# A change to a kernel

A Trainium2 kernel in Tile for eight cores. Each change is traced through the code before it is run; then its result is given, and at the end why.

## The inputs

From the reference program:

~~~python
D_MODEL = 1024
BATCH = 1
SEQ = 1024
DEPTH = 2
D_BRANCH = D_MODEL
S5_GROUP = 16
S5_GROUPS = D_BRANCH // S5_GROUP
S5_STATE = 64
S5_DT_MIN = 1e-3
S5_DT_MAX = 1e-1
POOL_WINDOWS = (2, 4, 8, 16)
POOL_GROUP = D_BRANCH // len(POOL_WINDOWS)
CONV_EXPAND = 2
D_CONV = CONV_EXPAND * D_MODEL
CONV_WIDTH = 3
N_EVEN = (DEPTH + 1) // 2
N_ODD = DEPTH // 2
RMS_EPS = 1e-6
kernel_name = "hybrid_s5_pool_shortconv_trunk"
~~~

The reference program's inputs, by name, type and shape, before any split over the cores:

~~~text
x: bfloat16 [1, 1024, 1024]
norm_g: bfloat16 [2, 1024]
final_g: bfloat16 [1024]
ev_w_in: bfloat16 [1, 1024, 4096]
ev_w_out: bfloat16 [1, 2048, 1024]
s5_a_re: bfloat16 [1, 64, 64]
s5_a_im: bfloat16 [1, 64, 64]
s5_log_dt: bfloat16 [1, 64]
s5_b_re: bfloat16 [1, 64, 64, 16]
s5_b_im: bfloat16 [1, 64, 64, 16]
s5_c_re: bfloat16 [1, 64, 16, 64]
s5_c_im: bfloat16 [1, 64, 16, 64]
s5_d: bfloat16 [1, 1024]
s5_w_glu: bfloat16 [1, 1024, 2048]
s5_b_glu: bfloat16 [1, 2048]
pool_w: bfloat16 [1, 4, 256, 256]
pool_scale: bfloat16 [1, 1024]
sc_w_in: bfloat16 [1, 1024, 8192]
sc_conv_w: bfloat16 [1, 3, 2048]
sc_conv_b: bfloat16 [1, 2048]
sc_w_out: bfloat16 [1, 2048, 1024]
~~~

## The kernel

This version passes the check below. Parts that the changes do not touch are left out, as marked.

~~~python
import math
import numpy as np
import concourse.bass as bass
from concourse import mybir
ACT = mybir.ActivationFunctionType
ALU = mybir.AluOpType
F32 = mybir.dt.float32
BF16 = mybir.dt.bfloat16
G = [list(range(8))]
SH = ("core_a", "core_b", "hbm")
MAGIC = 12582912.0
TWO_PI = 6.283185
T = 8
C = 128
def input_shard_spec():
    return {
        "s5_a_re": (None, SH, None),
        "s5_a_im": (None, SH, None),
        "s5_log_dt": (None, SH),
        "s5_b_re": (None, SH, None, None),
        "s5_b_im": (None, SH, None, None),
        "s5_c_re": (None, SH, None, None),
# ... lines 23 to 27 left out
    }
def _consts(nc):
    ident = np.eye(128, dtype=np.float32)
    f = np.zeros((128, 9 * 4 + C + 32), np.float32)
# ... lines 32 to 52 left out
def kernel(tc, ins, outs):
    nc = tc.nc
    out = outs[0]
    V, S, P, PE = nc.vector, nc.scalar, nc.gpsimd, nc.tensor
    SP = nc.sync
    def gate(dma, on):
        tc.add_manual_dep(
            dma.ins, on.ins.name,
            mybir.DependencyInfo(mybir.DependencyClass.Sync, mybir.DependencyReason.DATA),
            reason="prefetch order",
        )
    k_ident, k_consts, k_windows = _consts(nc)
    pid = nc.partition_id()
    with tc.sbuf_pool(name="keep", bufs=1) as kp, tc.manual_schedule():
        xo = kp.tile([128, 1024], BF16, name="xo")
        SP.dma_start(out=xo[:], in_=ins["x"][0][bass.ds(pid * 128, 128), :])
        vr1 = kp.tile([12, 128], BF16, name="vr1")
        vr2 = kp.tile([26, 128], BF16, name="vr2")
        ld = kp.tile([4, 2], BF16, name="ld")
        identf = kp.tile([128, 256], F32, name="identf")
        S.dma_start(out=identf[:], in_=k_ident[:, :])
        S.dma_start(out=vr1[4:8, :], in_=ins["s5_a_re"][0].rearrange("(q g) p -> q (g p)", g=2))
        S.dma_start(out=vr1[8:12, :], in_=ins["s5_a_im"][0].rearrange("(q g) p -> q (g p)", g=2))
        g0 = kp.tile([128, 1024], BF16, name="g0")
        SP.dma_start(out=g0[:], in_=ins["norm_g"][0:1, :].to_broadcast([128, 1024]))
        SP.dma_start(out=ld[:], in_=ins["s5_log_dt"][0].rearrange("(q g) -> q g", g=2))
        kc = kp.tile([128, 36 + C + 32], F32, name="kc")
        P.dma_start(out=kc[:], in_=k_consts[:, :])
        bri = kp.tile([128, 2, 4, 16], BF16, name="bri")
        cri = kp.tile([128, 2, 2, 64], BF16, name="cri")
        w_in = kp.tile([128, 4, 8, 128], BF16, name="w_in")
        def load_w_in(o):
            return SP.dma_start(
                out=w_in[:, o],
                in_=ins["ev_w_in"][0][:, bass.ds(pid * 128 + o * 1024, 128)].rearrange("(k p) n -> p k n", p=128))
# ... lines 88 to 93 left out
        w_glu = kp.tile([128, 8, 2048], BF16, name="w_glu")
        w_pool = kp.tile([128, 8, 256], BF16, name="w_pool")
        w_out = kp.tile([128, 16, 1024], BF16, name="w_out")
        w_sc = kp.tile([128, 8, 4, 256], BF16, name="w_sc")
        wtab = kp.tile([128, 20], F32, name="wtab")
        xr = kp.tile([128, 2, 512], BF16, name="xr")
        g1 = kp.tile([128, 512], BF16, name="g1")
        fg = kp.tile([128, 512], BF16, name="fg")
        hT = kp.tile([128, 2, 8, 512], BF16, name="hT")
        hTo = kp.tile([128, 2, 512], BF16, name="hTo")
        gas = kp.tile([128, 8, 128], BF16, name="gas")
        gar = kp.tile([128, 8, 128], BF16, name="gar")
        gds = kp.tile([128, 8, 2, 128], BF16, name="gds")
        gdr = kp.tile([128, 8, 2, 128], BF16, name="gdr")
        ys = kp.tile([128, 8, 128], BF16, name="ys")
        yr = kp.tile([128, 8, 128], BF16, name="yr")
        ident = kp.tile([128, 128], BF16, name="ident")
        VA = kp.tile([128, 12], F32, name="VA")
        VB = kp.tile([128, 26], F32, name="VB")
        VH = kp.tile([128, 8], F32, name="VH")
        junk = kp.tile([128, 1024], BF16, name="junk")
        ss = kp.tile([128, 8], F32, name="ss")
        rstd = kp.tile([128, 8], F32, name="rstd")
        rin = kp.tile([128, 4], F32, name="rin")
        mhalf = kp.tile([128, 1], F32, name="mhalf")
        hpi = kp.tile([128, 1], F32, name="hpi")
        h1 = kp.tile([128, 2, 512], F32, name="h1")
        pairm = identf[:, 128:256]
        hT1 = hT[:].rearrange("p a r f -> p (a r f)").rearrange("p (j r f) -> p j r f", j=4, r=8)
        hT2 = hT[:].rearrange("p h r f -> p h (r f)").rearrange("p h (a r f) -> p h a r f", a=2, r=8)
        def hT_rhs(k, th):
            return hT1[:, k // 2, th * 4 : th * 4 + 4, (k % 2) * 128 : (k % 2) * 128 + 128]
        with tc.psum_pool(name="ps", bufs=1) as ps, tc.sbuf_pool(name="s5", bufs=1) as sp:
            bt = sp.tile([128, 2, 8, 4, 32], BF16, name="bt")
            D = sp.tile([128, 2, 9, 4, 32], BF16, name="D")
            KL = sp.tile([128, 8, 32], BF16, name="KL")
            dg = sp.tile([128, 32], BF16, name="dg")
            sv = sp.tile([128, 2, 4, C], BF16, name="sv")
            decay = sp.tile([128, 4, C], F32, name="decay")
            def clear_half(t_):
                for g in range(2):
                    P.memset(t_[64 * g : 64 * g + 64, :, :, :, 16 - 16 * g : 32 - 16 * g].rearrange("p r k q h -> p (r k q) h"), 0.0)
            with tc.collective(replica_groups=G, shared_outs=[hT[:]], sems=4) as cc:
# ... lines 137 to 139 left out
                xs = sp.tile([128, 1024], BF16, name="xs", tag="xs")
# ... lines 141 to 144 left out
                vps = ps.tile([128, 12], BF16, name="vps", tag="wa", bufs=1)
# ... lines 146 to 149 left out
                dt_ = sp.tile([128, 4], F32, name="dt_")
                S.activation(out=dt_[:], in_=VA[:, 0:4], func=ACT.Exp)
                AR, AI = VA[:, 4:8], VA[:, 8:12]
                tps = []
                for j in range(4):
                    xq = slice(256 * j, 256 * j + 256)
                    V.scalar_tensor_tensor(out=xs[:, xq], in0=xo[:, xq], scalar=rstd[:, 0:1], in1=g0[:, xq], op0=ALU.mult, op1=ALU.mult)
                    tp = ps.tile([128, 2, 128], BF16, name="tp%d" % j, tag="by"[j % 2], bufs=2)
# ... lines 158 to 162 left out
                    if j == 1:
                        ldr = sp.tile([128, 4], F32, name="ldr")
                        V.tensor_tensor(out=ldr[:], in0=AR, in1=dt_[:], op=ALU.mult)
                        phi = sp.tile([128, 4], F32, name="phi")
                        V.scalar_tensor_tensor(out=phi[:], in0=AI, scalar=1.0 / (2 * math.pi), in1=dt_[:], op0=ALU.mult, op1=ALU.mult)
                        kk = kc[:, 0:36].rearrange("p (k q) -> p k q", q=4)
                        ek = sp.tile([128, 9, 4], F32, name="ek")
                        V.tensor_tensor(out=ek[:], in0=kk, in1=ldr[:].unsqueeze(1).to_broadcast([128, 9, 4]), op=ALU.mult)
                        S.activation(out=ek[:], in_=ek[:], func=ACT.Exp)
                        ph = sp.tile([128, 36], F32, name="ph")
                        rn = sp.tile([128, 36], F32, name="rn")
# ... lines 174 to 177 left out
                cps = ps.tile([128, 2, 128], BF16, name="cps", tag="wb", bufs=1)
# ... lines 179 to 189 left out
                pabs = sp.tile([128, 36], F32, name="pabs")
                sc = sp.tile([128, 2, 9, 4], F32, name="sc")
# ... lines 192 to 194 left out
                cm = sp.tile([128, 3, 4, 16], BF16, name="cm")
# ... lines 196 to 198 left out
                t4 = sp.tile([128, 8, 4], F32, name="t4")
# ... lines 200 to 203 left out
                chp = sp.tile([128, 4, C], F32, name="chp")
                cha = sp.tile([128, 4, C], F32, name="cha", tag="xd")
                chr_ = sp.tile([128, 4, C], F32, name="chr_", tag="xe")
                V.tensor_tensor(out=chp[:], in0=kc[:, 36 : 36 + C].unsqueeze(1).to_broadcast([128, 4, C]),
                                in1=ph[:, 32:36].unsqueeze(2).to_broadcast([128, 4, C]), op=ALU.mult)
                L = sp.tile([128, 2, 9, 4], F32, name="L")
                V.tensor_tensor(out=L[:, 0], in0=ek[:], in1=sc[:, 1], op=ALU.mult)
                V.tensor_tensor(out=L[:, 1], in0=ek[:], in1=sc[:, 0], op=ALU.mult)
                Lx = sp.tile([128, 2, 9, 4, 16], BF16, name="Lx")
# ... lines 213 to 224 left out
                b4 = sp.tile([128, 4, 4, 16], F32, name="b4")
                bb = sp.tile([128, 2, 4, 16], BF16, name="bb")
# ... lines 227 to 232 left out
                def powers(dst, kn, br_, bi_, nbr):
                    lre, lim = Lx[:, 0, 0:kn], Lx[:, 1, 0:kn]
                    bre = br_.unsqueeze(1).to_broadcast([128, kn, 4, 16])
                    bim = bi_.unsqueeze(1).to_broadcast([128, kn, 4, 16])
                    p = [sp.tile([128, kn, 4, 16], BF16, name="bp%d" % i, tag="bp%d" % i) for i in range(4)]
                    V.tensor_tensor(out=p[0][:], in0=lre, in1=bre, op=ALU.mult)
                    V.tensor_tensor(out=p[1][:], in0=lim, in1=bim, op=ALU.mult)
                    V.tensor_tensor(out=p[2][:], in0=lre, in1=bim, op=ALU.mult)
                    for g in range(2):
                        pr = slice(64 * g, 64 * g + 64)
                        V.tensor_tensor(out=dst[pr, 0, :, :, 16 * g : 16 * g + 16], in0=p[0][pr], in1=p[1][pr], op=ALU.subtract)
                    if nbr is not None:
                        bre = nbr.unsqueeze(1).to_broadcast([128, kn, 4, 16])
                    V.tensor_tensor(out=p[3][:], in0=lim, in1=bre, op=ALU.mult)
                    for g in range(2):
                        pr = slice(64 * g, 64 * g + 64)
                        V.tensor_tensor(out=dst[pr, 1, :, :, 16 * g : 16 * g + 16], in0=p[3][pr], in1=p[2][pr],
                                        op=ALU.add if nbr is None else ALU.subtract)
                powers(bt, 8, bb[:, 0], bb[:, 1], None)
                V.tensor_scalar(out=chr_[:], in0=chp[:], scalar1=MAGIC, scalar2=MAGIC, op0=ALU.add, op1=ALU.subtract)
                V.tensor_tensor(out=chp[:], in0=chp[:], in1=chr_[:], op=ALU.subtract)
                trig = sp.tile([128, 2, 4, C], BF16, name="trig")
# ... lines 255 to 258 left out
                for j in range(4):
                    cc.wait_inc(cc.sems[j], incs[j], acquire=[hT1[:, j]])
            for o in (1, 3):
                gate(load_w_in(o), trig1)
# ... lines 263 to 271 left out
            for k in range(4):
                d = SP.dma_start(out=w_glu[:, 2 * k : 2 * k + 2, :],
                                 in_=ins["s5_w_glu"][0][k * 256 : k * 256 + 256, :].rearrange("(k p) n -> p k n", p=128))
            SP.dma_start(out=w_pool[:], in_=ins["pool_w"][0].rearrange("g (k p) n -> p (g k) n", p=128))
            def proj(tiles, o, ks):
                for k in ks:
                    for th in range(2):
                        PE.matmul(out=tiles[th][:].rearrange("p (r f) -> p r f", r=4), lhsT=w_in[:, o, k, :], rhs=hT_rhs(k, th),
                                  start=(k == 0), stop=(k == 7))
            def pair(nm, tag):
                return [ps.tile([128, 512], F32, name="%s%d" % (nm, th), tag=tag, bufs=2) for th in range(2)]
            lo, hi = range(4), range(4, 8)
            wrm = ps.tile([128, 512], F32, name="wrm", tag="wa", bufs=1)
            for i in range(9):
                PE.matmul(out=wrm[:], lhsT=ident[:], rhs=g0[:, 0:512], start=True, stop=True)
            vps2 = ps.tile([128, 26], BF16, name="vps2", tag="wb", bufs=1)
            WBp = [ps.tile([128, 8, 128], BF16, name="WBp%d" % r, tag=("wa", "wb")[r], bufs=1) for r in range(2)]
            WB = sp.tile([128, 2, 8, 128], BF16, name="WB")
            u = sp.tile([128, 1024], BF16, name="u")
# ... lines 291 to 300 left out
            proj(ua, 0, range(4, 6))
            proj(ub_, 2, range(4, 6))
            for r in range(2):
                for k in range(8):
                    PE.transpose(out=WBp[r][:, k, :], in_=bt[:, r, k].rearrange("p q f -> p (q f)"), identity=ident[:])
                (S.copy if r else V.tensor_copy)(out=WB[:, r], in_=WBp[r][:])
            proj(ua, 0, range(6, 8))
            S.copy(out=u[:, 0:512], in_=ua[0][:])
            V.tensor_copy(out=u[:, 512:1024], in_=ua[1][:])
            V.tensor_scalar(out=dg[:], in0=kc[:, 36 + C :], scalar1=VB[:, 16:17], scalar2=None, op0=ALU.mult)
            proj(ub_, 2, range(6, 8))
            V.tensor_scalar(out=cm[:, 2], in0=cm[:, 0], scalar1=-1.0, scalar2=None, op0=ALU.mult)
            powers(D, 9, cm[:, 0], cm[:, 1], cm[:, 2])
            W = [ps.tile([128, 2, 512], F32, name="W%d" % i, tag=("wa", "wb")[i], bufs=1) for i in range(2)]
            Wb = sp.tile([128, 2, 4, C], BF16, name="Wb", tag="xs")
            for r in range(2):
# ... lines 317 to 321 left out
                V.tensor_copy(out=Wb[:, r, 2:4], in_=W[1][:, :, r * C : r * C + C])
            S.copy(out=decay[:, :, 1:C], in_=ek[:, 8, :].unsqueeze(2).to_broadcast([128, 4, C - 1]))
            klp = ps.tile([128, 8, 32], F32, name="klp", tag="b", bufs=2)
# ... lines 325 to 332 left out
            N = 1024
            ub = sp.tile([128, 16 + N], F32, name="ub", tag="xc")
            pa = sp.tile([128, 16 + N], F32, name="pa", tag="xa")
            pb = sp.tile([128, 16 + N], F32, name="pb", tag="xb")
            for t_ in (ub, pa, pb):
                P.memset(t_[:, 0:16], 0.0)
            wre, wim = Wb[:, 0], Wb[:, 1]
            m = [sp.tile([128, 4, C], BF16, name="m%d" % i, tag="bp%d" % i) for i in range(4)]
            vr = sp.tile([128, 2, 4, C], BF16, name="vr", tag="xd")
            rr = sp.tile([128, 2, 4, C], BF16, name="rr", tag="xe")
# ... lines 343 to 352 left out
            for th in range(2):
                S.copy(out=ub[:, 16 + th * 512 : 528 + th * 512], in_=ub_[th][:])
# ... lines 355 to 361 left out
            V.tensor_tensor(out=sv[:, 1, :, 1:C], in0=m[2][:, :, 0:e], in1=m[3][:, :, 0:e], op=ALU.add)
            def gates(o, view):
                gm = pair("gm%d" % o, "b")
                proj(gm, o, range(8))
                for th in range(2):
                    S.activation(out=view[:, :, th * 64 : th * 64 + 64],
                                 in_=gm[th][:].rearrange("p (s f) -> p s f", s=8), func=ACT.Silu)
            gma = pair("gma", "b")
            proj(gma, 1, lo)
            yp = [ps.tile([128, 4, C], F32, name="yp%d" % b, tag="y", bufs=2) for b in range(2)]
# ... lines 372 to 378 left out
            V.scalar_tensor_tensor(out=pb[:, 16:], in0=pa[:, 14 : 14 + N], scalar=wtab[:, 1:2], in1=pa[:, 16:], op0=ALU.mult, op1=ALU.add)
# ... lines 380 to 397 left out
            proj(gma, 1, hi)
            for th in range(2):
                S.activation(out=gas[:, :, th * 64 : th * 64 + 64],
                             in_=gma[th][:].rearrange("p (s f) -> p s f", s=8), func=ACT.Silu)
            gal = V.tensor_scalar(out=gas[:], in0=gas[:], scalar1=0.5, scalar2=None, op0=ALU.mult)
            gates(3, gds[:, :, 0, :])
            gdl = V.tensor_scalar(out=gds[:, :, 0, :], in0=gds[:, :, 0, :], scalar1=VB[:, 17:18], scalar2=None, op0=ALU.mult)
            def load_w_out(k):
                return SP.dma_start(out=w_out[:, 4 * k : 4 * k + 4, :],
                                    in_=ins["ev_w_out"][0][512 * k : 512 * k + 512, :].rearrange("(k p) n -> p k n", p=128))
            def load_w_sc(o):
                return SP.dma_start(
                    out=w_sc[:, :, o, :],
                    in_=ins["sc_w_in"][0][:, bass.ds(pid * 256 + o * 2048, 256)].rearrange("(k p) n -> p k n", p=128))
            with tc.collective(replica_groups=G, shared_outs=[gar[:], yr[:], gdr[:]], sems=3) as cc:
                incs, trg = [], []
                for i, (d_, s_) in enumerate(((yr, ys), (gar, gas), (gdr, gds))):
# ... lines 415 to 417 left out
                for i, d_ in enumerate((yr, gar, gdr)):
                    cc.wait_inc(cc.sems[i], incs[i], acquire=[d_[:]])
            load_w_out(2)
            gate(load_w_out(3), gal)
# ... lines 422 to 432 left out
        psx = tc.psum_pool(name="psm", bufs=1)
        with tc.sbuf_pool(name="l1", bufs=1) as lp:
            w_so = lp.tile([128, 16, 1024], BF16, name="w_so")
            fs = lp.tile([128, 2, 512], BF16, name="fs")
            halves = (slice(0, 256), slice(256, 512))
            def square(src, i):
                for a in range(2):
                    S.activation(out=junk[:, halves[a]], in_=src[:, halves[a]], func=ACT.Square, accum_out=ss[:, 2 * i + a : 2 * i + a + 1])
            def pair_mean(ps, i, tag, bufs):
                sq = ps.tile([128, 1], F32, name="sq%d" % i, tag=tag, bufs=bufs)
                for a in range(2):
                    PE.matmul(out=sq[:], lhsT=pairm, rhs=ss[:, 2 * i + a : 2 * i + a + 1], start=(a == 0), stop=(a == 1))
                V.tensor_scalar(out=rin[:, i : i + 1], in0=sq[:], scalar1=1e-6, scalar2=None, op0=ALU.add)
                P.tensor_tensor(out=rstd[:, 1 + i : 2 + i], in0=rin[:, i : i + 1], in1=mhalf[:], op=ALU.pow)
            def scale(src, i, gvec, dst):
                for a in range(2):
                    V.scalar_tensor_tensor(out=dst[:, halves[a]], in0=src[:, halves[a]], scalar=rstd[:, 1 + i : 2 + i],
                                           in1=gvec[:, halves[a]], op0=ALU.mult, op1=ALU.mult)
            def residual(dst, psum, res):
                for a in range(2):
                    V.tensor_tensor(out=dst[:, halves[a]], in0=psum[:, halves[a]], in1=res[:, halves[a]], op=ALU.add)
            with psx as ps, tc.sbuf_pool(name="mid", bufs=1) as sp:
                yab = sp.tile([128, 16, 128], BF16, name="yab")
                xs = sp.tile([128, 2, 512], BF16, name="xs")
                op = [ps.tile([128, 512], F32, name="op%d" % h, tag="op%d" % h, bufs=1) for h in range(2)]
                with tc.collective(replica_groups=G, shared_outs=[hT[:]], sems=3) as cc:
                    for ot in range(8):
                        gp = ps.tile([128, 2, 128], F32, name="gp", tag="gp", bufs=2)
# ... lines 461 to 464 left out
                        sg = sp.tile([128, 128], F32, name="sg", tag="sg", bufs=3)
                        S.activation(out=sg[:], in_=gp[:, 1, :], func=ACT.Tanh, bias=VH[:, ot : ot + 1], scale=0.5)
                        t1 = sp.tile([128, 128], F32, name="t1", tag="t1", bufs=3)
# ... lines 468 to 472 left out
                        pp = ps.tile([128, 4, 128], F32, name="pp", tag="pp", bufs=2)
# ... lines 474 to 478 left out
                        V.tensor_tensor(out=yab[:, 8 + 4 * hf : 12 + 4 * hf, :], in0=pp[:], in1=gdr[:, 4 * hf : 4 * hf + 4, 0, :], op=ALU.mult)
                    def oproj(h, k, first, last):
                        for n in range(2):
                            PE.matmul(out=op[h][64 * n : 64 * n + 64, :], lhsT=yab[:, k, h * 64 : h * 64 + 64],
                                      rhs=w_out[:, k, n * 512 : n * 512 + 512], start=first, stop=last)
                    def transposes(h):
                        tp = [ps.tile([128, 2, 128], BF16, name="tp%d" % a, tag="pp", bufs=2) for a in range(2)]
                        for c in range(4):
                            PE.transpose(out=tp[c // 2][:, c % 2, :], in_=xs[:, h, c * 128 : c * 128 + 128], identity=ident[:])
                        S.copy(out=hTo[:, h, 0:256], in_=tp[0][:].rearrange("p k f -> p (k f)"))
                        return V.tensor_copy(out=hTo[:, h, 256:512], in_=tp[1][:].rearrange("p k f -> p (k f)"))
                    def gather(h, a=None):
                        if a is None:
                            return cc.remote_dma_broadcast_einops(
                                hT2[:, h], hTo[:, h].rearrange("p (a f) -> p a f", a=2), remote_sem=cc.sems[2], repeat="R p a f -> S p a R f")
                        return cc.remote_dma_broadcast_einops(
                            hT2[:, h, a], hTo[:, h, 256 * a : 256 * a + 256], remote_sem=cc.sems[a], repeat="R p f -> S p R f")
# ... lines 496 to 508 left out
                    for k in order[12:]:
# ... lines 510 to 512 left out
                    wrm = ps.tile([128, 512], F32, name="wrm2", tag="gp", bufs=2)
                    def warm(n):
                        for i in range(n):
                            PE.matmul(out=wrm[:], lhsT=ident[:], rhs=g0[:, 0:512], start=True, stop=True)
                    warm(4)
                    pair_mean(ps, 1, "sq", 1)
                    scale(h1[:, 1], 1, g1, xs[:, 1])
                    e1 = transposes(1)
                    i1 = gather(1)
                    for a in range(2):
                        cc.wait_inc(cc.sems[a], i0[a], acquire=[hT2[:, 0, a]])
                    cc.wait_inc(cc.sems[2], i1, acquire=[hT[:, 1]])
                for o in (3, 1):
                    gate(load_w_sc(o), e0)
# ... lines 527 to 530 left out
            with tc.psum_pool(name="ps3", bufs=1) as ps, tc.sbuf_pool(name="p4", bufs=1) as sp:
                y2s = sp.tile([128, 2, 2, 8, 64], BF16, name="y2s")
                y2r = sp.tile([128, 2, 2, 8, 64], BF16, name="y2r")
                fr = w_glu[:, 0:4, :].rearrange("p (h a) f -> p h (a f)", h=2)
                vv = [sp.tile([128, 2 + 1024], BF16, name="v%d" % ct) for ct in range(2)]
                for ct in range(2):
                    V.memset(vv[ct][:, 0:2], 0.0)
                fo = [ps.tile([128, 512], F32, name="fo%d" % h, tag="fo%d" % h, bufs=1) for h in range(2)]
                def conv_block(th, ct, hook=(None, None)):
                    v = vv[ct]
                    pt = {}
                    for o in (0, 2, 3, 1):
                        p_ = ps.tile([128, 512], F32, name="p%d" % o, tag="pt", bufs=5)
                        for i, k in enumerate((0, 1, 4, 5, 2, 3, 6, 7)):
                            n, c = k // 4, k % 4
                            PE.matmul(out=p_[:].rearrange("p (r f) -> p r f", r=8), lhsT=w_sc[:, k, o, ct * 128 : ct * 128 + 128],
                                      rhs=hT2[:, th, c // 2, :, (c % 2) * 128 + n * 64 : (c % 2) * 128 + n * 64 + 64], start=(i == 0), stop=(i == 7))
                        pt[o] = p_
                        if o == hook[0]:
                            hook[1]()
                    xin = sp.tile([128, 512], BF16, name="xin", tag="xin", bufs=2)
                    S.copy(out=xin[:], in_=pt[0][:])
                    b0 = 2 + th * 512
                    V.tensor_tensor(out=v[:, b0 : b0 + 512], in0=pt[2][:], in1=xin[:], op=ALU.mult)
                    sg = sp.tile([128, 512], BF16, name="sgl", tag="sgl", bufs=2)
                    S.activation(out=sg[:], in_=pt[3][:], func=ACT.Silu)
                    c0 = sp.tile([128, 512], BF16, name="c0", tag="c0", bufs=2)
                    c1 = sp.tile([128, 512], BF16, name="c1", tag="c1", bufs=2)
                    V.tensor_scalar(out=c0[:], in0=v[:, b0 : b0 + 512], scalar1=VB[:, 22 + ct : 23 + ct], scalar2=VB[:, 24 + ct : 25 + ct], op0=ALU.mult, op1=ALU.add)
                    V.scalar_tensor_tensor(out=c1[:], in0=v[:, b0 - 1 : b0 + 511], scalar=VB[:, 20 + ct : 21 + ct], in1=c0[:], op0=ALU.mult, op1=ALU.add)
                    V.scalar_tensor_tensor(out=c0[:], in0=v[:, b0 - 2 : b0 + 510], scalar=VB[:, 18 + ct : 19 + ct], in1=c1[:], op0=ALU.mult, op1=ALU.add)
                    V.tensor_tensor(out=c0[:], in0=c0[:], in1=sg[:], op=ALU.mult)
                    V.tensor_tensor(out=y2s[:, th, ct].rearrange("p s f -> p (s f)"), in0=pt[1][:], in1=c0[:], op=ALU.mult)
                def out_proj(th, ct):
                    for r in range(8):
                        for n in range(2):
                            PE.matmul(out=fo[th][64 * n : 64 * n + 64, :], lhsT=y2r[:, th, ct, r, :], rhs=w_so[:, 2 * r + ct, n * 512 : n * 512 + 512],
                                      start=(ct == 0 and r == 0), stop=(ct == 1 and r == 7))
                with tc.collective(replica_groups=G, shared_outs=[y2r[:], fr], sems=6) as cc:
                    incs = {}
                    def send(th, ct):
                        i = 2 * th + ct
                        incs[i] = cc.remote_dma_broadcast_einops(
                            y2r[:, th, ct], y2s[:, th, ct], remote_sem=cc.sems[i], rearrange="R p S f -> S p R f")
                    def recv(th, ct):
                        i = 2 * th + ct
                        cc.wait_inc(cc.sems[i], incs[i], acquire=[y2r[:, th, ct]])
                    def finish(th):
                        residual(h1[:, th], fo[th], h1[:, th])
                        square(h1[:, th], 2 + th)
                    def finish2(th):
                        pair_mean(ps, 2 + th, "sq", 1)
                        scale(h1[:, th], 2 + th, fg, fs[:, th])
                        incs[4 + th] = cc.remote_dma_broadcast_einops(
                            fr[:, th].rearrange("p (r f) -> p r f", r=8), fs[:, th], remote_sem=cc.sems[4 + th], repeat="R p f -> S p R f")
                    def store(th):
                        cc.wait_inc(cc.sems[4 + th], incs[4 + th], acquire=[fr[:, th]])
                        for n in range(2):
                            SP.dma_start(out=out[0][th * 512 : th * 512 + 512, n * 512 : n * 512 + 512].rearrange("(r t) f -> t r f", t=64),
                                         in_=fr[64 * n : 64 * n + 64, th].rearrange("p (r f) -> p r f", r=8))
                    conv_block(0, 0)
# ... lines 592 to 601 left out
                    conv_block(1, 1, (0, lambda: finish2(0)))
# ... lines 603 to 612 left out
~~~

## The check

Each version is built for the chip and then run in the instruction-level simulator with its race detector on. The run must end, and the outputs must be finite and agree with the reference within bounds. A version can fail by a data race, a semaphore race, a deadlock, NaN or inf, wrong values, a read of memory that it has not written, or a refusal by the build. The simulator fills memory that was never written with NaN and refuses most reads of bytes that still belong to an earlier tile. Tile gives a tile its slot at its first write; tiles of one tag take their slots in the order in which the code first writes them, while other ready work may be reordered; a deadlock over slots is found when the kernel is built.

## Change 1, to the kernel above

~~~diff
--- before.py
+++ after.py
@@ -204,7 +204,7 @@
                 chp = sp.tile([128, 4, C], F32, name="chp")
                 cha = sp.tile([128, 4, C], F32, name="cha", tag="xd")
                 chr_ = sp.tile([128, 4, C], F32, name="chr_", tag="xe")
-                V.tensor_tensor(out=chp[:], in0=kc[:, 36 : 36 + C].unsqueeze(1).to_broadcast([128, 4, C]),
+                P.tensor_tensor(out=chp[:], in0=kc[:, 36 : 36 + C].unsqueeze(1).to_broadcast([128, 4, C]),
                                 in1=ph[:, 32:36].unsqueeze(2).to_broadcast([128, 4, C]), op=ALU.mult)
                 L = sp.tile([128, 2, 9, 4], F32, name="L")
                 V.tensor_tensor(out=L[:, 0], in0=ek[:], in1=sc[:, 1], op=ALU.mult)
@@ -230,27 +230,32 @@
                 V.tensor_tensor(out=b4[:, 3], in0=fim, in1=bri[:, 0], op=ALU.mult)
                 V.tensor_tensor(out=bb[:, 0], in0=b4[:, 0], in1=b4[:, 1], op=ALU.subtract)
                 V.tensor_tensor(out=bb[:, 1], in0=b4[:, 2], in1=b4[:, 3], op=ALU.add)
-                def powers(dst, kn, br_, bi_, nbr):
+                def products(kn, br_, bi_, nbr, eng, nm):
                     lre, lim = Lx[:, 0, 0:kn], Lx[:, 1, 0:kn]
-                    bre = br_.unsqueeze(1).to_broadcast([128, kn, 4, 16])
-                    bim = bi_.unsqueeze(1).to_broadcast([128, kn, 4, 16])
-                    p = [sp.tile([128, kn, 4, 16], BF16, name="bp%d" % i, tag="bp%d" % i) for i in range(4)]
-                    V.tensor_tensor(out=p[0][:], in0=lre, in1=bre, op=ALU.mult)
-                    V.tensor_tensor(out=p[1][:], in0=lim, in1=bim, op=ALU.mult)
-                    V.tensor_tensor(out=p[2][:], in0=lre, in1=bim, op=ALU.mult)
+                    bre, bim, nre = (b_.unsqueeze(1).to_broadcast([128, kn, 4, 16]) for b_ in (br_, bi_, nbr))
+                    def prod(i, a, b):
+                        p_ = sp.tile([128, kn, 4, 16], BF16, name=nm + str(i), tag=nm + str(i))
+                        eng.tensor_tensor(out=p_[:], in0=a, in1=b, op=ALU.mult)
+                        return p_
+                    return prod, lre, lim, bre, bim, nre
+                def spread(dst, r, a, b, op, eng):
                     for g in range(2):
                         pr = slice(64 * g, 64 * g + 64)
-                        V.tensor_tensor(out=dst[pr, 0, :, :, 16 * g : 16 * g + 16], in0=p[0][pr], in1=p[1][pr], op=ALU.subtract)
-                    if nbr is not None:
-                        bre = nbr.unsqueeze(1).to_broadcast([128, kn, 4, 16])
-                    V.tensor_tensor(out=p[3][:], in0=lim, in1=bre, op=ALU.mult)
-                    for g in range(2):
-                        pr = slice(64 * g, 64 * g + 64)
-                        V.tensor_tensor(out=dst[pr, 1, :, :, 16 * g : 16 * g + 16], in0=p[3][pr], in1=p[2][pr],
-                                        op=ALU.add if nbr is None else ALU.subtract)
-                powers(bt, 8, bb[:, 0], bb[:, 1], None)
+                        eng.tensor_tensor(out=dst[pr, r, :, :, 16 * g : 16 * g + 16], in0=a[pr], in1=b[pr], op=op)
+                P.tensor_scalar(out=cm[:, 2], in0=cm[:, 0], scalar1=-1.0, scalar2=None, op0=ALU.mult)
+                prod, lre, lim, bre, bim, nre = products(9, cm[:, 0], cm[:, 1], cm[:, 2], P, "dp")
+                dp2 = prod(2, lre, bim)
+                dp3 = prod(3, lim, nre)
+                prod, lre, lim, bre, bim, _ = products(8, bb[:, 0], bb[:, 1], bb[:, 0], V, "bp")
+                bp0 = prod(0, lre, bre)
+                bp1 = prod(1, lim, bim)
+                bp2 = prod(2, lre, bim)
+                spread(bt, 0, bp0, bp1, ALU.subtract, V)
+                bp3 = prod(3, lim, bre)
+                spread(bt, 1, bp2, bp3, ALU.add, V)
                 V.tensor_scalar(out=chr_[:], in0=chp[:], scalar1=MAGIC, scalar2=MAGIC, op0=ALU.add, op1=ALU.subtract)
-                V.tensor_tensor(out=chp[:], in0=chp[:], in1=chr_[:], op=ALU.subtract)
+                P.tensor_tensor(out=chp[:], in0=chp[:], in1=chr_[:], op=ALU.subtract)
+                spread(D, 1, dp3, dp2, ALU.subtract, P)
                 trig = sp.tile([128, 2, 4, C], BF16, name="trig")
                 sinT, cosT = trig[:, 0], trig[:, 1]
                 S.activation(out=cha[:], in_=chp[:], func=ACT.Abs)
@@ -258,8 +263,6 @@
                 S.activation(out=sinT, in_=chp[:], func=ACT.Sin, scale=TWO_PI)
                 for j in range(4):
                     cc.wait_inc(cc.sems[j], incs[j], acquire=[hT1[:, j]])
-            for o in (1, 3):
-                gate(load_w_in(o), trig1)
             for i, (d_, s_) in enumerate((
                 (vr2[0:16, :], ins["s5_b_glu"][0].rearrange("(k p) -> k p", p=128)),
                 (vr2[16:17, :], ins["s5_d"][:, :]),
@@ -269,6 +272,8 @@
                 (wtab[:], k_windows[bass.ds(pid, 1), :, :].rearrange("o p n -> (o p) n")),
             )):
                 SP.dma_start(out=d_, in_=s_)
+            for o in (1, 3):
+                gate(load_w_in(o), trig1)
             for k in range(4):
                 d = SP.dma_start(out=w_glu[:, 2 * k : 2 * k + 2, :],
                                  in_=ins["s5_w_glu"][0][k * 256 : k * 256 + 256, :].rearrange("(k p) n -> p k n", p=128))
@@ -282,7 +287,7 @@
                 return [ps.tile([128, 512], F32, name="%s%d" % (nm, th), tag=tag, bufs=2) for th in range(2)]
             lo, hi = range(4), range(4, 8)
             wrm = ps.tile([128, 512], F32, name="wrm", tag="wa", bufs=1)
-            for i in range(9):
+            for i in range(4):
                 PE.matmul(out=wrm[:], lhsT=ident[:], rhs=g0[:, 0:512], start=True, stop=True)
             vps2 = ps.tile([128, 26], BF16, name="vps2", tag="wb", bufs=1)
             WBp = [ps.tile([128, 8, 128], BF16, name="WBp%d" % r, tag=("wa", "wb")[r], bufs=1) for r in range(2)]
@@ -298,19 +303,26 @@
             PE.transpose(out=vps2[:], in_=vr2[:], identity=ident[0:26, 0:26])
             S.copy(out=VB[:], in_=vps2[:])
             S.activation(out=VH[:], in_=vps2[:, 8:16], func=ACT.Copy, scale=0.5)
-            proj(ua, 0, range(4, 6))
-            proj(ub_, 2, range(4, 6))
+            proj(ua, 0, range(4, 8))
             for r in range(2):
                 for k in range(8):
                     PE.transpose(out=WBp[r][:, k, :], in_=bt[:, r, k].rearrange("p q f -> p (q f)"), identity=ident[:])
-                (S.copy if r else V.tensor_copy)(out=WB[:, r], in_=WBp[r][:])
-            proj(ua, 0, range(6, 8))
-            S.copy(out=u[:, 0:512], in_=ua[0][:])
-            V.tensor_copy(out=u[:, 512:1024], in_=ua[1][:])
+            for th in range(2):
+                S.copy(out=u[:, 512 * th : 512 * th + 512], in_=ua[th][:])
+            V.tensor_copy(out=WB[:, 0], in_=WBp[0][:])
+            S.copy(out=WB[:, 1], in_=WBp[1][:])
             V.tensor_scalar(out=dg[:], in0=kc[:, 36 + C :], scalar1=VB[:, 16:17], scalar2=None, op0=ALU.mult)
-            proj(ub_, 2, range(6, 8))
-            V.tensor_scalar(out=cm[:, 2], in0=cm[:, 0], scalar1=-1.0, scalar2=None, op0=ALU.mult)
-            powers(D, 9, cm[:, 0], cm[:, 1], cm[:, 2])
+            prod, lre, lim, bre, bim, _ = products(9, cm[:, 0], cm[:, 1], cm[:, 2], V, "bp")
+            bp0 = prod(0, lre, bre)
+            bp1 = prod(1, lim, bim)
+            spread(D, 0, bp0, bp1, ALU.subtract, V)
+            proj(ub_, 2, range(4, 6))
+            N = 1024
+            ub = sp.tile([128, 16 + N], F32, name="ub", tag="xc")
+            pa = sp.tile([128, 16 + N], F32, name="pa", tag="xa")
+            pb = sp.tile([128, 16 + N], F32, name="pb", tag="xb")
+            for t_ in (ub, pa, pb):
+                P.memset(t_[:, 0:16], 0.0)
             W = [ps.tile([128, 2, 512], F32, name="W%d" % i, tag=("wa", "wb")[i], bufs=1) for i in range(2)]
             Wb = sp.tile([128, 2, 4, C], BF16, name="Wb", tag="xs")
             for r in range(2):
@@ -319,8 +331,11 @@
                         PE.matmul(out=W[q // 2][:, q % 2, r * C : r * C + C], lhsT=WB[32 * q : 32 * q + 32, r, T - 1 - t, :],
                                   rhs=uv[32 * q : 32 * q + 32, :, t], start=(t == 0), stop=(t == T - 1))
                 S.copy(out=Wb[:, r, 0:2], in_=W[0][:, :, r * C : r * C + C])
-                V.tensor_copy(out=Wb[:, r, 2:4], in_=W[1][:, :, r * C : r * C + C])
+                S.copy(out=Wb[:, r, 2:4], in_=W[1][:, :, r * C : r * C + C])
             S.copy(out=decay[:, :, 1:C], in_=ek[:, 8, :].unsqueeze(2).to_broadcast([128, 4, C - 1]))
+            proj(ub_, 2, range(6, 8))
+            for th in range(2):
+                S.copy(out=ub[:, 16 + th * 512 : 528 + th * 512], in_=ub_[th][:])
             klp = ps.tile([128, 8, 32], F32, name="klp", tag="b", bufs=2)
             for r in range(2):
                 for q in range(4):
@@ -330,12 +345,6 @@
                 qs = slice(32 * q, 32 * q + 32)
                 PE.matmul(out=klp[qs, 0, :], lhsT=ident[qs, qs], rhs=dg[qs, :], start=False, stop=True, skip_group_check=True)
             S.copy(out=KL[:], in_=klp[:])
-            N = 1024
-            ub = sp.tile([128, 16 + N], F32, name="ub", tag="xc")
-            pa = sp.tile([128, 16 + N], F32, name="pa", tag="xa")
-            pb = sp.tile([128, 16 + N], F32, name="pb", tag="xb")
-            for t_ in (ub, pa, pb):
-                P.memset(t_[:, 0:16], 0.0)
             wre, wim = Wb[:, 0], Wb[:, 1]
             m = [sp.tile([128, 4, C], BF16, name="m%d" % i, tag="bp%d" % i) for i in range(4)]
             vr = sp.tile([128, 2, 4, C], BF16, name="vr", tag="xd")
@@ -350,8 +359,6 @@
                 V.tensor_tensor_scan(out=rr[:, r].rearrange("p q c -> p (q c)"),
                                      data0=decay[:].rearrange("p q c -> p (q c)"), data1=vr[:, r].rearrange("p q c -> p (q c)"),
                                      initial=0.0, op0=ALU.mult, op1=ALU.add)
-            for th in range(2):
-                S.copy(out=ub[:, 16 + th * 512 : 528 + th * 512], in_=ub_[th][:])
             P.tensor_tensor(out=pa[:, 16:], in0=ub[:, 16:], in1=ub[:, 15 : 15 + N], op=ALU.add)
             e = C - 1
             V.tensor_tensor(out=m[0][:], in0=cosT, in1=rr[:, 0], op=ALU.mult)
@@ -368,6 +375,10 @@
                                  in_=gm[th][:].rearrange("p (s f) -> p s f", s=8), func=ACT.Silu)
             gma = pair("gma", "b")
             proj(gma, 1, lo)
+            proj(gma, 1, hi)
+            for th in range(2):
+                S.activation(out=gas[:, :, th * 64 : th * 64 + 64],
+                             in_=gma[th][:].rearrange("p (s f) -> p s f", s=8), func=ACT.Silu)
             yp = [ps.tile([128, 4, C], F32, name="yp%d" % b, tag="y", bufs=2) for b in range(2)]
             for b in range(2):
                 for k in range(4 * b + 4):
@@ -376,6 +387,7 @@
                         qs = slice(32 * q, 32 * q + 32)
                         PE.matmul(out=yp[b][qs, t0 - 4 * b : 4, :], lhsT=KL[qs, k, :], rhs=uT[qs, t0 - k : 4 * b + 4 - k, :],
                                   start=(k == 0), stop=False, skip_group_check=True)
+            gal = V.tensor_scalar(out=gas[:], in0=gas[:], scalar1=0.5, scalar2=None, op0=ALU.mult)
             V.scalar_tensor_tensor(out=pb[:, 16:], in0=pa[:, 14 : 14 + N], scalar=wtab[:, 1:2], in1=pa[:, 16:], op0=ALU.mult, op1=ALU.add)
             V.scalar_tensor_tensor(out=pa[:, 16:], in0=pb[:, 12 : 12 + N], scalar=wtab[:, 2:3], in1=pb[:, 16:], op0=ALU.mult, op1=ALU.add)
             V.scalar_tensor_tensor(out=pb[:, 16:], in0=pa[:, 8 : 8 + N], scalar=wtab[:, 3:4], in1=pa[:, 16:], op0=ALU.mult, op1=ALU.add)
@@ -395,11 +407,6 @@
                     gel = S.activation(
                         out=ys[:, :, h * 64 : h * 64 + 64].rearrange("p s (j t) -> p t s j", t=T)[:, 4 * b : 4 * b + 4],
                         in_=yp[b][:, :, h * 64 : h * 64 + 64].rearrange("p t (s j) -> p t s j", j=8), func=ACT.Gelu_apprx_tanh)
-            proj(gma, 1, hi)
-            for th in range(2):
-                S.activation(out=gas[:, :, th * 64 : th * 64 + 64],
-                             in_=gma[th][:].rearrange("p (s f) -> p s f", s=8), func=ACT.Silu)
-            gal = V.tensor_scalar(out=gas[:], in0=gas[:], scalar1=0.5, scalar2=None, op0=ALU.mult)
             gates(3, gds[:, :, 0, :])
             gdl = V.tensor_scalar(out=gds[:, :, 0, :], in0=gds[:, :, 0, :], scalar1=VB[:, 17:18], scalar2=None, op0=ALU.mult)
             def load_w_out(k):
@@ -411,14 +418,14 @@
                     in_=ins["sc_w_in"][0][:, bass.ds(pid * 256 + o * 2048, 256)].rearrange("(k p) n -> p k n", p=128))
             with tc.collective(replica_groups=G, shared_outs=[gar[:], yr[:], gdr[:]], sems=3) as cc:
                 incs, trg = [], []
-                for i, (d_, s_) in enumerate(((yr, ys), (gar, gas), (gdr, gds))):
+                for i, (d_, s_) in enumerate(((gar, gas), (yr, ys), (gdr, gds))):
                     pat = "R p S a f -> S p R a f" if i == 2 else "R p S f -> S p R f"
                     incs.append(cc.remote_dma_broadcast_einops(d_[:], s_[:], remote_sem=cc.sems[i], rearrange=pat))
                     trg.append(cc.last_trigger)
-                for i, d_ in enumerate((yr, gar, gdr)):
+                for i, d_ in enumerate((gar, yr, gdr)):
                     cc.wait_inc(cc.sems[i], incs[i], acquire=[d_[:]])
             load_w_out(2)
-            gate(load_w_out(3), gal)
+            gate(load_w_out(3), gel)
             gate(load_w_out(0), gdl)
             load_w_out(1)
             for h in range(2):
@@ -451,13 +458,48 @@
             def residual(dst, psum, res):
                 for a in range(2):
                     V.tensor_tensor(out=dst[:, halves[a]], in0=psum[:, halves[a]], in1=res[:, halves[a]], op=ALU.add)
-            with psx as ps, tc.sbuf_pool(name="mid", bufs=1) as sp:
+            with psx as ps, tc.sbuf_pool(name="mid", bufs=1) as sp, tc.sbuf_pool(name="p4", bufs=1) as sp4:
                 yab = sp.tile([128, 16, 128], BF16, name="yab")
                 xs = sp.tile([128, 2, 512], BF16, name="xs")
-                op = [ps.tile([128, 512], F32, name="op%d" % h, tag="op%d" % h, bufs=1) for h in range(2)]
+                op = [ps.tile([128, 512], F32, name="op%d" % h, tag="fo%d" % h, bufs=1) for h in range(2)]
+                y2s = sp4.tile([128, 2, 2, 8, 64], BF16, name="y2s")
+                y2r = sp4.tile([128, 2, 2, 8, 64], BF16, name="y2r")
+                fr = w_glu[:, 0:4, :].rearrange("p (h a) f -> p h (a f)", h=2)
+                vv = [sp4.tile([128, 2 + 1024], BF16, name="v%d" % ct) for ct in range(2)]
+                for ct in range(2):
+                    V.memset(vv[ct][:, 0:2], 0.0)
+                def conv_block(th, ct, hook={}):
+                    v = vv[ct]
+                    pt = {}
+                    for o in (0, 2, 3, 1):
+                        p_ = ps.tile([128, 512], F32, name="p%d" % o, tag="pt", bufs=5)
+                        for i, k in enumerate((0, 1, 4, 5, 2, 3, 6, 7)):
+                            n, c = k // 4, k % 4
+                            PE.matmul(out=p_[:].rearrange("p (r f) -> p r f", r=8), lhsT=w_sc[:, k, o, ct * 128 : ct * 128 + 128],
+                                      rhs=hT2[:, th, c // 2, :, (c % 2) * 128 + n * 64 : (c % 2) * 128 + n * 64 + 64], start=(i == 0), stop=(i == 7))
+                        pt[o] = p_
+                        hook.get(o, int)()
+                    xin = sp4.tile([128, 512], BF16, name="xin", tag="xin", bufs=2)
+                    S.copy(out=xin[:], in_=pt[0][:])
+                    b0 = 2 + th * 512
+                    V.tensor_tensor(out=v[:, b0 : b0 + 512], in0=pt[2][:], in1=xin[:], op=ALU.mult)
+                    sg = sp4.tile([128, 512], BF16, name="sgl", tag="sgl", bufs=2)
+                    S.activation(out=sg[:], in_=pt[3][:], func=ACT.Silu)
+                    c0 = sp4.tile([128, 512], BF16, name="c0", tag="c0", bufs=2)
+                    c1 = sp4.tile([128, 512], BF16, name="c1", tag="c1", bufs=2)
+                    V.tensor_scalar(out=c0[:], in0=v[:, b0 : b0 + 512], scalar1=VB[:, 22 + ct : 23 + ct], scalar2=VB[:, 24 + ct : 25 + ct], op0=ALU.mult, op1=ALU.add)
+                    V.scalar_tensor_tensor(out=c1[:], in0=v[:, b0 - 1 : b0 + 511], scalar=VB[:, 20 + ct : 21 + ct], in1=c0[:], op0=ALU.mult, op1=ALU.add)
+                    V.scalar_tensor_tensor(out=c0[:], in0=v[:, b0 - 2 : b0 + 510], scalar=VB[:, 18 + ct : 19 + ct], in1=c1[:], op0=ALU.mult, op1=ALU.add)
+                    V.tensor_tensor(out=c0[:], in0=c0[:], in1=sg[:], op=ALU.mult)
+                    V.tensor_tensor(out=y2s[:, th, ct].rearrange("p s f -> p (s f)"), in0=pt[1][:], in1=c0[:], op=ALU.mult)
+                def out_proj(th, ct):
+                    for r in range(8):
+                        for n in range(2):
+                            PE.matmul(out=fo[th][64 * n : 64 * n + 64, :], lhsT=y2r[:, th, ct, r, :], rhs=w_so[:, 2 * r + ct, n * 512 : n * 512 + 512],
+                                      start=(ct == 0 and r == 0), stop=(ct == 1 and r == 7))
                 with tc.collective(replica_groups=G, shared_outs=[hT[:]], sems=3) as cc:
                     for ot in range(8):
-                        gp = ps.tile([128, 2, 128], F32, name="gp", tag="gp", bufs=2)
+                        gp = ps.tile([128, 2, 128], F32, name="gp", tag="pt", bufs=5)
                         for s in (1, 0):
                             for k in range(8):
                                 PE.matmul(out=gp[:, s, :], lhsT=w_glu[:, k, s * 1024 + ot * 128 : s * 1024 + ot * 128 + 128],
@@ -470,7 +512,7 @@
                         if ot < 5 or ot > 6:
                             continue
                         hf = ot - 5
-                        pp = ps.tile([128, 4, 128], F32, name="pp", tag="pp", bufs=2)
+                        pp = ps.tile([128, 4, 128], F32, name="pp", tag="pt", bufs=5)
                         for i in range(4):
                             o2 = 4 * hf + i
                             for kt in range(2):
@@ -482,7 +524,7 @@
                             PE.matmul(out=op[h][64 * n : 64 * n + 64, :], lhsT=yab[:, k, h * 64 : h * 64 + 64],
                                       rhs=w_out[:, k, n * 512 : n * 512 + 512], start=first, stop=last)
                     def transposes(h):
-                        tp = [ps.tile([128, 2, 128], BF16, name="tp%d" % a, tag="pp", bufs=2) for a in range(2)]
+                        tp = [ps.tile([128, 2, 128], BF16, name="tp%d" % a, tag="pt", bufs=5) for a in range(2)]
                         for c in range(4):
                             PE.transpose(out=tp[c // 2][:, c % 2, :], in_=xs[:, h, c * 128 : c * 128 + 128], identity=ident[:])
                         S.copy(out=hTo[:, h, 0:256], in_=tp[0][:].rearrange("p k f -> p (k f)"))
@@ -506,66 +548,34 @@
                         oproj(1, k, False, False)
                     e0 = transposes(0)
                     i0 = [gather(0, a) for a in range(2)]
+                    for o in (3, 1):
+                        gate(load_w_sc(o), e0)
                     for k in order[12:]:
                         oproj(1, k, False, k == 7)
                     residual(h1[:, 1], op[1], xr[:, 1])
                     square(h1[:, 1], 1)
-                    wrm = ps.tile([128, 512], F32, name="wrm2", tag="gp", bufs=2)
+                    wrm = ps.tile([128, 512], F32, name="wrm2", tag="pt", bufs=5)
                     def warm(n):
                         for i in range(n):
                             PE.matmul(out=wrm[:], lhsT=ident[:], rhs=g0[:, 0:512], start=True, stop=True)
-                    warm(4)
-                    pair_mean(ps, 1, "sq", 1)
-                    scale(h1[:, 1], 1, g1, xs[:, 1])
-                    e1 = transposes(1)
-                    i1 = gather(1)
+                    warm(10)
+                    def second_half():
+                        pair_mean(ps, 1, "sq", 1)
+                        scale(h1[:, 1], 1, g1, xs[:, 1])
+                    ev = {}
+                    def second_send():
+                        ev[1] = transposes(1)
+                        ev["i"] = gather(1)
                     for a in range(2):
                         cc.wait_inc(cc.sems[a], i0[a], acquire=[hT2[:, 0, a]])
-                    cc.wait_inc(cc.sems[2], i1, acquire=[hT[:, 1]])
-                for o in (3, 1):
-                    gate(load_w_sc(o), e0)
+                    conv_block(0, 0, {0: second_half, 2: second_send})
+                    cc.wait_inc(cc.sems[2], ev["i"], acquire=[hT[:, 1]])
+                    e1 = ev[1]
                 for k in range(4):
                     d = SP.dma_start(out=w_so[:, 4 * k : 4 * k + 4, :],
                                      in_=ins["sc_w_out"][0][512 * k : 512 * k + 512, :].rearrange("(k p) n -> p k n", p=128))
                     gate(d, e1)
-            with tc.psum_pool(name="ps3", bufs=1) as ps, tc.sbuf_pool(name="p4", bufs=1) as sp:
-                y2s = sp.tile([128, 2, 2, 8, 64], BF16, name="y2s")
-                y2r = sp.tile([128, 2, 2, 8, 64], BF16, name="y2r")
-                fr = w_glu[:, 0:4, :].rearrange("p (h a) f -> p h (a f)", h=2)
-                vv = [sp.tile([128, 2 + 1024], BF16, name="v%d" % ct) for ct in range(2)]
-                for ct in range(2):
-                    V.memset(vv[ct][:, 0:2], 0.0)
                 fo = [ps.tile([128, 512], F32, name="fo%d" % h, tag="fo%d" % h, bufs=1) for h in range(2)]
-                def conv_block(th, ct, hook=(None, None)):
-                    v = vv[ct]
-                    pt = {}
-                    for o in (0, 2, 3, 1):
-                        p_ = ps.tile([128, 512], F32, name="p%d" % o, tag="pt", bufs=5)
-                        for i, k in enumerate((0, 1, 4, 5, 2, 3, 6, 7)):
-                            n, c = k // 4, k % 4
-                            PE.matmul(out=p_[:].rearrange("p (r f) -> p r f", r=8), lhsT=w_sc[:, k, o, ct * 128 : ct * 128 + 128],
-                                      rhs=hT2[:, th, c // 2, :, (c % 2) * 128 + n * 64 : (c % 2) * 128 + n * 64 + 64], start=(i == 0), stop=(i == 7))
-                        pt[o] = p_
-                        if o == hook[0]:
-                            hook[1]()
-                    xin = sp.tile([128, 512], BF16, name="xin", tag="xin", bufs=2)
-                    S.copy(out=xin[:], in_=pt[0][:])
-                    b0 = 2 + th * 512
-                    V.tensor_tensor(out=v[:, b0 : b0 + 512], in0=pt[2][:], in1=xin[:], op=ALU.mult)
-                    sg = sp.tile([128, 512], BF16, name="sgl", tag="sgl", bufs=2)
-                    S.activation(out=sg[:], in_=pt[3][:], func=ACT.Silu)
-                    c0 = sp.tile([128, 512], BF16, name="c0", tag="c0", bufs=2)
-                    c1 = sp.tile([128, 512], BF16, name="c1", tag="c1", bufs=2)
-                    V.tensor_scalar(out=c0[:], in0=v[:, b0 : b0 + 512], scalar1=VB[:, 22 + ct : 23 + ct], scalar2=VB[:, 24 + ct : 25 + ct], op0=ALU.mult, op1=ALU.add)
-                    V.scalar_tensor_tensor(out=c1[:], in0=v[:, b0 - 1 : b0 + 511], scalar=VB[:, 20 + ct : 21 + ct], in1=c0[:], op0=ALU.mult, op1=ALU.add)
-                    V.scalar_tensor_tensor(out=c0[:], in0=v[:, b0 - 2 : b0 + 510], scalar=VB[:, 18 + ct : 19 + ct], in1=c1[:], op0=ALU.mult, op1=ALU.add)
-                    V.tensor_tensor(out=c0[:], in0=c0[:], in1=sg[:], op=ALU.mult)
-                    V.tensor_tensor(out=y2s[:, th, ct].rearrange("p s f -> p (s f)"), in0=pt[1][:], in1=c0[:], op=ALU.mult)
-                def out_proj(th, ct):
-                    for r in range(8):
-                        for n in range(2):
-                            PE.matmul(out=fo[th][64 * n : 64 * n + 64, :], lhsT=y2r[:, th, ct, r, :], rhs=w_so[:, 2 * r + ct, n * 512 : n * 512 + 512],
-                                      start=(ct == 0 and r == 0), stop=(ct == 1 and r == 7))
                 with tc.collective(replica_groups=G, shared_outs=[y2r[:], fr], sems=6) as cc:
                     incs = {}
                     def send(th, ct):
@@ -588,7 +598,6 @@
                         for n in range(2):
                             SP.dma_start(out=out[0][th * 512 : th * 512 + 512, n * 512 : n * 512 + 512].rearrange("(r t) f -> t r f", t=64),
                                          in_=fr[64 * n : 64 * n + 64, th].rearrange("p (r f) -> p r f", r=8))
-                    conv_block(0, 0)
                     send(0, 0)
                     conv_block(0, 1)
                     send(0, 1)
@@ -599,7 +608,7 @@
                     out_proj(0, 0)
                     out_proj(0, 1)
                     finish(0)
-                    conv_block(1, 1, (0, lambda: finish2(0)))
+                    conv_block(1, 1, {0: lambda: finish2(0)})
                     send(1, 1)
                     recv(1, 0)
                     out_proj(1, 0)
~~~

### Trace

1. The diff, in order:
 - `chp` product moves from V to P.
 - `powers` becomes `products`/`prod`/`spread`; tags bp0..bp3 stay, dp2 and dp3 are new; `cm[:, 2]`, the imaginary half of D and the `chp` subtraction go to P.
 - `gate(load_w_in(o), trig1)` moves behind the small SP loads.
 - `wrm` runs 4 times instead of 9.
 - `ua` finishes earlier; one u copy and one Wb copy change engine; the `ub`/`pa`/`pb` memsets and the `ub` copies move up; `D` real half comes before W.
 - `gma` hi and `gas` move ahead of `yp`; `gal` moves up to behind its `KL` matmuls.
 - Sends become gar, yr, gdr; `load_w_out(3)` is gated on `gel`.
 - psm now spans both phases, with tags fo0, fo1, pt (5), sq; p4 is open beside mid.
 - w_sc gates move into the collective; `conv_block(0, 0)` runs there with hooks; the hook becomes a dict.

2. P operands. `chp`, `kc`, `ph`, `cm`, `Lx`, dp and D are all `sp`/`kp` tiles, so SBUF. The Trainium skill says GpSimd cannot touch PSUM; none of these is PSUM. Multiply, subtract and tensor_scalar are plain elementwise operations. Each output partition reads its own partition, so no Q7 core reads another core's share. Legal.

3. Algebra of D and bt. Old D imaginary: p3 = lim*cm2, p2 = lre*cm1, result p3 - p2. New: dp2 = `prod(2, lre, bim)`, dp3 = `prod(3, lim, nre)`, `spread(D, 1, dp3, dp2, ALU.subtract, P)`: identical. Old bt imaginary: p3 + p2; new bp2 + bp3: equal. D real: bp0 - bp1 in both. `cm[:, 2]` is written by P before dp3 reads it; `cm[:, 0]` and `cm[:, 1]` were set earlier (lines left out, after `cm =`).
 Could a `clear_half(D)` in an unseen place erase the result? For g=0 it clears columns 16:32 on partitions 0..63 and spread writes 0:16; for g=1 it clears 0:16 and spread writes 16:32. Disjoint wherever it stands.

4. bp slots, one buffer each. bp0: bt product, D product, m[0]. bp1 likewise. bp2 and bp3: bt, then m[2], m[3]. Every next first write follows the preceding `spread` on the same V stream, and Tile's release adds the ordering. The dp tags have one tile each. Does P wait in a circle? P does the chp product, cm2, dp2, dp3, the subtraction (needing V's `chr_`), then D. V reaches `chr_` after the bt products, which need `bb` and Lx, not dp. No cycle.

5. PSUM of the S5 phase. wa: vps, wrm, WBp0, W0. wb: cps, vps2, WBp1, W1. W waits for the WB copies, which wait only for transposes. `ua` and `ub_` creation is left out. Could klp (tag b) wait on `ub_`? The ub copies now precede klp's matmuls in the code, and the ua copies precede both, so either tag assignment has its reader ahead. gma then needs klp freed; `S.copy(out=KL[:], in_=klp[:])` stands before it. gm3 needs gma freed; the gas activations now stand earlier still. Closed.
 Coverage of k: ua 4..7 in one call; ub_ 4..5 then 6..7, so `stop=(k == 7)` is met once and nothing repeats. All u copies precede W.

6. `ub`, `pa`, `pb` (xc, xa, xb) are first written earlier, but the text crossed holds only the W loop, decay and klp, none of them with those tags. `ub[:, 0:16]` is memset and `ub[:, 16:]` copied before the P addition. Complete.

7. Gate names. `gel` is assigned in the loop before `load_w_out(3)`; `gal` precedes the send. Send i and wait i use the same order (gar, yr, gdr) with sems[i] and incs[i]; gdr stays at i == 2, so `pat` is right.

8. PSUM of the merged phase: fo0 1 + fo1 1 + pt 5 + sq 1 = 8 banks, the full 8. Lines 496 to 508 are partly left out, so a further tag there cannot be excluded; none is printed.
 fo reuses op's slots: op[1] is read by `residual(h1[:, 1], op[1], xr[:, 1])` before out_proj; op[0]'s reader lies in the left-out lines before `e0`. 

9. Do the pt slots deadlock in `conv_block(0, 0)`? First writes: p0, p2, tp0, tp1, p3, p1: six tiles over five slots. p0 and p2 are read only after all four matmul groups. p3 takes the fifth slot, after wrm2, which has no reader, is released. p1 needs one of tp0 and tp1, whose readers are the two hTo copies, already written before p3. The allocator takes from a free pool, so a freed tp slot serves. Even if p0's slot were chosen, `S.copy(out=xin[:], in_=pt[0][:])` needs only p0, and ACT's work ahead of it needs transposes that precede p1 on PE. No cycle. In `conv_block(0, 1)` four new tiles follow readers already emitted.

10. Hooks. After o=0, second_half: sq matmuls, `rin`, pow, scale into xs[:, 1]. After o=2, transposes read xs[:, 1] and gather(1) sends hTo[:, 1] into hT2[:, 1]. Conv(0,0) reads only hT2[:, 0], both halves acquired before it by sems 0 and 1. The sem 2 wait covers hT[:, 1] and comes before any th=1 block. `ev["i"]` is set by then. For the other o, `hook.get(o, int)()` calls `int()`, harmless.
 w_sc o=3 and o=1 are loaded ahead of conv, gated on `e0`, emitted earlier on V. First read follows the load.

11. SBUF, with mid and p4 both open; tiles padded to 32 bytes. keep:
 - xo 2048, vr1 256, vr2 256, ld 32, identf 1024, g0 2048, kc 800, bri 256, cri 512: 7232.
 - w_in 8192, w_glu 32768, w_pool 4096, w_out 32768, w_sc 16384, wtab 96: 101536.
 - xr 2048, g1 1024, fg 1024, hT 16384, hTo 2048: 124064.
 - gas, gar 4096; gds, gdr 8192; ys, yr 4096: 140448.
 - ident 256, VA 64, VB 128, VH 32, junk 2048, five small 160, h1 4096: 147232.
 l1: 32768 + 2048 gives 182048. mid: 4096 + 2048 + 1536 + 1536 gives 191264. p4: y2s 4096, y2r 4096, vv 2 x 2080, four double-buffered tags 8192, together 20544: 211808.
 About 212,800 bytes are usable, leaving about 1,000 bytes. Does a left-out mid tile break this? The diff context accounts for much of lines 461 to 478 as matmuls and control; lines 496 to 508 are not fully visible. On printed tiles it fits, narrowly. The skill's 208 KiB is approximate.

12. fr is a w_glu view; its last GLU reads precede the next collective that shares it. y2r has its own p4 bytes. vv columns 0:2 are memset before conv.

13. No step reached a failure. The riskiest new access is conv's p1 taking a sixth pt tile, closed by the hTo copies that free tp0 and tp1. The remaining doubt is the SBUF margin of about 1,000 bytes, which would show first as a build refusal. The forecast is a pass.

Verdict before the run: it passes the check (chance of passing: 77 in 100).

### Result

The version passed the check.

## Why change 1 passed

A near version read memory that it had not written, or went out of bounds:

~~~text
concourse.bass_interp.WorkerFailure: Worker process crashed during simulation: 1 (exit code 1), 2 (exit code 1), 3 (exit code 1), 4 (exit code 1), 5 (exit code 1), 6 (exit code 1), 7 (exit code 1), 8 (exit code 1)
Worker 1 raised RuntimeError: Attempt to read data for sbuf tensor w_sc_132 (id: 19) accessed memory that's uninitialized
(The other workers' errors are in this exception's `raised`, and on stderr.)
~~~

From that version to this one:

~~~diff
--- before.py
+++ after.py
@@ -549,4 +549,6 @@
                     e0 = transposes(0)
                     i0 = [gather(0, a) for a in range(2)]
+                    for o in (3, 1):
+                        gate(load_w_sc(o), e0)
                     for k in order[12:]:
                         oproj(1, k, False, k == 7)
@@ -570,6 +572,4 @@
                     cc.wait_inc(cc.sems[2], ev["i"], acquire=[hT[:, 1]])
                     e1 = ev[1]
-                for o in (3, 1):
-                    gate(load_w_sc(o), e0)
                 for k in range(4):
                     d = SP.dma_start(out=w_so[:, 4 * k : 4 * k + 4, :],
~~~

The easiest break was the early `conv_block(0, 0, {0: second_half, 2: second_send})`. Its matmuls take `lhsT=w_sc[:, k, o, ct * 128 : ct * 128 + 128]` for o in (0, 2, 3, 1), so all four slices of `w_sc` must have a writer earlier in the code.

In the passing version `for o in (3, 1): gate(load_w_sc(o), e0)` stands right after the two `gather(0, a)` calls, ahead of that block. Tile orders a read after a write it has already traced, so the loads come first; `gate` adds only a wait on `e0`, which is assigned just above.

The near version had the same two lines after the collective, behind `conv_block`. Its run stopped with "sbuf tensor w_sc_132 ... accessed memory that's uninitialized". The message names the tensor, not the slice or instruction. Likely the reader is the o = 3 group of `conv_block(0, 0)`, since o = 0 and o = 2 come first and their loads stand in lines partly left out.

The deciding rule, that a read depends only on writes traced before it, comes from Tile's tracking by access history; the two-hunk difference and the message confirm it. In the kernel before the change the gates also stood after the collective, but `conv_block(0, 0)` came later still, in the `ps3` block, so code order protected it there.

On a chip. No chip run of this version is shown, and a pass in the simulator leaves that open.

The trace in hindsight. The forecast was right. Step 10 decided it: "w_sc o=3 and o=1 are loaded ahead of conv", which is exactly what the near version lacked. The final step instead ranked the sixth `pt` tile and the SBUF margin as the risks.

Step 2 is false in "so no Q7 core reads another core's share": the Q7 cores are counted from an operand's start partition, so the g = 1 half of `spread(D, 1, dp3, dp2, ALU.subtract, P)`, which starts at partition 64, reads `dp3` and `dp2` with other cores than those that wrote them as 128-partition tiles. That read needs a wait on the writer, which the step did not look for; the pass shows only that the check reported no fault there.

The pass settles the builder doubts: 8 PSUM banks in step 8, six `pt` tiles over five slots in step 9, and the printed 211808 bytes in step 11. Steps 3, 5, 8 and 11 leaned partly on left-out lines.

To carry over. When a consumer is moved ahead in a Tile kernel, check that every slice it reads, here each `o` of `w_sc`, has its load earlier in the code; a gate on the load does not order a reader placed before it.
